# Gated linear attention reworked from 128-token pairs to single 64-token chunks: score tiles, level masks, state recurrence and output accumulation

A Trainium2 kernel in Tile, reviewed for correctness before it was run.

## The reference

~~~python
import jax
import jax.numpy as jnp
from jax import lax
import numpy as np
D_MODEL = 1024
BATCH = 1
SEQ = 1024
DEPTH = 1
CHUNK = 64
D_MIX = D_MODEL
RET_WIDTH = D_MIX // 2
RET_HEADS = 4
RET_DK = RET_WIDTH // RET_HEADS
RET_DV = RET_WIDTH // RET_HEADS
ROPE_BASE = 10000.0
GLA_WIDTH = D_MIX - RET_WIDTH
GLA_HEADS = 4
GLA_KEY_WIDTH = GLA_WIDTH // 2
GLA_DK = GLA_KEY_WIDTH // GLA_HEADS
GLA_DV = GLA_WIDTH // GLA_HEADS
GLA_GATE_RANK = 16
GLA_GATE_TAU = 16.0
D_FF = 4 * D_MODEL
LN_EPS = 1e-5
DEEPNORM_ALPHA = (2.0 * DEPTH) ** 0.25
DEEPNORM_BETA = (8.0 * DEPTH) ** -0.25
IN_SPLITS = (RET_WIDTH, RET_WIDTH, RET_WIDTH, RET_WIDTH,
             GLA_KEY_WIDTH, GLA_KEY_WIDTH, GLA_WIDTH, GLA_WIDTH, GLA_GATE_RANK)
D_IN_PROJ = sum(IN_SPLITS)
VALUE_SLOTS = (2, 6)
kernel_name = 'hybrid_retention_gla_deepnorm_adaln'
def _layer_norm(x, w=None, b=None):
    xf = x.astype(jnp.float32)
    mu = jnp.mean(xf, axis=-1, keepdims=True)
    var = jnp.mean(jnp.square(xf - mu), axis=-1, keepdims=True)
    y = (xf - mu) * lax.rsqrt(var + LN_EPS)
    if w is not None:
        y = y * w.astype(jnp.float32) + b.astype(jnp.float32)
    return y.astype(x.dtype)
def _head_norm(o, w, center):
    if center:
        o = o - jnp.mean(o, axis=-1, keepdims=True)
    o = o * lax.rsqrt(jnp.mean(jnp.square(o), axis=-1, keepdims=True) + LN_EPS)
    B, S, H, d = o.shape
    return o.reshape(B, S, H * d) * w.astype(jnp.float32)
def _rotary(x, pos):
    half = x.shape[-1] // 2
    inv = 1.0 / (ROPE_BASE ** jnp.linspace(0.0, 1.0, half, dtype=jnp.float32))
    ang = pos[:, None] * inv[None, :]
    cos = jnp.cos(ang)[:, None, :]
    sin = jnp.sin(ang)[:, None, :]
    x1, x2 = x[..., :half], x[..., half:]
    return jnp.concatenate([x1 * cos - x2 * sin, x2 * cos + x1 * sin], axis=-1)
def _retention(q, k, v):
    B, S, H, dk = q.shape
    dv = v.shape[-1]
    N = S // CHUNK
    log_gamma = jnp.log(1.0 - 2.0 ** (-5.0 - jnp.arange(H, dtype=jnp.float32)))
    pos = jnp.arange(S, dtype=jnp.float32)
    q = _rotary(q, pos) * (dk ** -0.5)
    k = _rotary(k, pos)
    qc = q.reshape(B, N, CHUNK, H, dk)
    kc = k.reshape(B, N, CHUNK, H, dk)
    vc = v.reshape(B, N, CHUNK, H, dv)
    idx = jnp.arange(CHUNK, dtype=jnp.float32)
    dist = jnp.abs(idx[:, None] - idx[None, :])
    intra_decay = jnp.exp(log_gamma[:, None, None] * dist)
    scores = jnp.einsum('bnchd,bnshd->bnhcs', qc, kc) * intra_decay
    o = jnp.einsum('bnhcs,bnshe->bnche', scores, vc)
    k_decay = jnp.exp(log_gamma[None, :] * (CHUNK - 1.0 - idx)[:, None])
    q_decay = jnp.exp(log_gamma[None, :] * (idx + 1.0)[:, None])
    chunk_decay = jnp.exp(log_gamma * CHUNK)[None, :, None, None]
    U = jnp.einsum('bnshd,bnshe->nbhde', kc * k_decay[:, :, None], vc)
    def step(R, U_i):
        return chunk_decay * R + U_i, R
    _, R_prev = lax.scan(step, jnp.zeros((B, H, dk, dv), jnp.float32), U)
    o = o + jnp.einsum('bnchd,nbhde->bnche', qc * q_decay[:, :, None], R_prev)
    return o.reshape(B, S, H, dv)
def _gla(q, k, v, log_a):
    B, S, H, dk = q.shape
    dv = v.shape[-1]
    N = S // CHUNK
    q = q * (dk ** -0.5)
    def to_chunks(t):
        return t.reshape(B, N, CHUNK, H, t.shape[-1]).transpose(1, 0, 2, 3, 4)
    def step(state, inp):
        qi, ki, vi, lai = inp
        b = jnp.cumsum(lai, axis=1)
        decay = jnp.exp(-jnp.abs(b[:, :, None] - b[:, None, :]))
        A = jnp.einsum('bthd,bshd,btshd->bhts', qi, ki, decay)
        o = jnp.einsum('bhts,bshe->bthe', A, vi)
        o = o + jnp.einsum('bthd,bhde->bthe', qi * jnp.exp(b), state)
        b_last = b[:, -1]
        new_state = jnp.exp(b_last)[..., None] * state + jnp.einsum(
            'bshd,bshe->bhde', ki * jnp.exp(b_last[:, None] - b), vi)
        return new_state, o
    _, o = lax.scan(step, jnp.zeros((B, H, dk, dv), jnp.float32),
                    (to_chunks(q), to_chunks(k), to_chunks(v), to_chunks(log_a)))
    return o.transpose(1, 0, 2, 3, 4).reshape(B, S, H, dv)
def _token_mixer(u, w_in, ret_norm_w, gla_gate_w, gla_gate_b, gla_norm_w, w_out):
    B, S, _ = u.shape
    proj = (u @ w_in).astype(jnp.float32)
    cuts = [int(v) for v in np.cumsum(IN_SPLITS)[:-1]]
    rq, rk, rv, rg, gq, gk, gv, gg, glr = jnp.split(proj, cuts, axis=-1)
    ro = _retention(rq.reshape(B, S, RET_HEADS, RET_DK),
                    rk.reshape(B, S, RET_HEADS, RET_DK),
                    rv.reshape(B, S, RET_HEADS, RET_DV))
    ro = _head_norm(ro, ret_norm_w, center=True) * jax.nn.silu(rg)
    gate_logit = glr @ gla_gate_w.astype(jnp.float32) + gla_gate_b.astype(jnp.float32)
    log_a = jax.nn.log_sigmoid(gate_logit) / GLA_GATE_TAU
    go = _gla(gq.reshape(B, S, GLA_HEADS, GLA_DK),
              gk.reshape(B, S, GLA_HEADS, GLA_DK),
              gv.reshape(B, S, GLA_HEADS, GLA_DV),
              log_a.reshape(B, S, GLA_HEADS, GLA_DK))
    go = _head_norm(go, gla_norm_w, center=False) * jax.nn.silu(gg)
    mixed = jnp.concatenate([ro, go], axis=-1).astype(u.dtype)
    return mixed @ w_out
def setup_inputs(seed: int = 0) -> dict:
    key = jax.random.key(seed)
    ks = jax.random.split(key, 16)
    nrm = jax.random.normal
    offs = np.concatenate([[0], np.cumsum(IN_SPLITS)])
    col_scale = np.ones((D_IN_PROJ,), np.float32)
    for slot in VALUE_SLOTS:
        col_scale[int(offs[slot]):int(offs[slot + 1])] = DEEPNORM_BETA
    return {
        'x': nrm(ks[0], (BATCH, SEQ, D_MODEL), jnp.float32),
        'c': nrm(ks[1], (BATCH, D_MODEL), jnp.float32),
        'w_ada': nrm(ks[2], (DEPTH, D_MODEL, 6 * D_MODEL), jnp.float32) * (0.5 * D_MODEL ** -0.5),
        'b_ada': 0.02 * nrm(ks[3], (DEPTH, 6 * D_MODEL), jnp.float32),
        'w_in': nrm(ks[4], (DEPTH, D_MODEL, D_IN_PROJ), jnp.float32) * (D_MODEL ** -0.5) * jnp.asarray(col_scale),
        'ret_norm_w': 1.0 + 0.02 * nrm(ks[5], (DEPTH, RET_WIDTH), jnp.float32),
        'gla_gate_w': nrm(ks[6], (DEPTH, GLA_GATE_RANK, GLA_KEY_WIDTH), jnp.float32) * (GLA_GATE_RANK ** -0.5),
        'gla_gate_b': 0.1 * nrm(ks[7], (DEPTH, GLA_KEY_WIDTH), jnp.float32),
        'gla_norm_w': 1.0 + 0.02 * nrm(ks[8], (DEPTH, GLA_WIDTH), jnp.float32),
        'w_out': nrm(ks[9], (DEPTH, D_MIX, D_MODEL), jnp.float32) * (D_MIX ** -0.5) * DEEPNORM_BETA,
        'ln1_w': 1.0 + 0.02 * nrm(ks[10], (DEPTH, D_MODEL), jnp.float32),
        'ln1_b': 0.02 * nrm(ks[11], (DEPTH, D_MODEL), jnp.float32),
        'w_ff1': nrm(ks[12], (DEPTH, D_MODEL, D_FF), jnp.float32) * (D_MODEL ** -0.5) * DEEPNORM_BETA,
        'w_ff2': nrm(ks[13], (DEPTH, D_FF, D_MODEL), jnp.float32) * (D_FF ** -0.5) * DEEPNORM_BETA,
        'ln2_w': 1.0 + 0.02 * nrm(ks[14], (DEPTH, D_MODEL), jnp.float32),
        'ln2_b': 0.02 * nrm(ks[15], (DEPTH, D_MODEL), jnp.float32),
    }
def reference(x, c, w_ada, b_ada, w_in, ret_norm_w, gla_gate_w, gla_gate_b, gla_norm_w,
              w_out, ln1_w, ln1_b, w_ff1, w_ff2, ln2_w, ln2_b):
    for l in range(DEPTH):
        mod = jax.nn.silu(c) @ w_ada[l] + b_ada[l]
        shift1, scale1, gate1, shift2, scale2, gate2 = jnp.split(mod, 6, axis=-1)
        u = _layer_norm(x) * (1.0 + scale1[:, None, :]) + shift1[:, None, :]
        m = _token_mixer(u, w_in[l], ret_norm_w[l], gla_gate_w[l], gla_gate_b[l],
                         gla_norm_w[l], w_out[l])
        x = _layer_norm(DEEPNORM_ALPHA * x + gate1[:, None, :] * m, ln1_w[l], ln1_b[l])
        u2 = _layer_norm(x) * (1.0 + scale2[:, None, :]) + shift2[:, None, :]
        f = jnp.square(jax.nn.relu(u2 @ w_ff1[l])) @ w_ff2[l]
        x = _layer_norm(DEEPNORM_ALPHA * x + gate2[:, None, :] * f, ln2_w[l], ln2_b[l])
    return x
_first_inputs = setup_inputs
def setup_inputs(seed=0):
    import zlib
    import numpy as np
    out = dict(_first_inputs(seed))
    spreads = {}
    factors = {'b_ada': 5.317,
     'ret_norm_w': 197.264,
     'gla_gate_w': 4.032,
     'gla_gate_b': 8.0,
     'gla_norm_w': 200.0,
     'ln1_w': 23.031,
     'ln1_b': 23.571,
     'ln2_w': 23.927,
     'ln2_b': 23.7,
     'w_ff1': 6.487,
     'w_ff2': 5.931}
    for name, (base, spread) in spreads.items():
        noise = np.random.default_rng([zlib.crc32(name.encode()), seed]).standard_normal(out[name].shape)
        drawn = base * np.exp(spread * noise) if base else spread * noise
        out[name] = jnp.asarray(drawn.astype(out[name].dtype))
    for name, factor in factors.items():
        out[name] = (out[name] * factor).astype(out[name].dtype)
    return out
_narrow_inputs = setup_inputs
def setup_inputs(seed=0):
    out = dict(_narrow_inputs(seed))
    wider = {'ret_norm_w': 4.21, 'gla_norm_w': 4.53, 'ln2_w': 3.31, 'ln2_b': 3.25}
    for name, times in wider.items():
        mean = out[name].mean()
        out[name] = (mean + times * (out[name] - mean)).astype(out[name].dtype)
    return out
_drawn_inputs = setup_inputs
def setup_inputs(seed=0):
    import zlib
    import numpy as np
    out = dict(_drawn_inputs(seed))
    spreads = {}
    factors = {}
    for name, (base, spread) in spreads.items():
        noise = np.random.default_rng([zlib.crc32(name.encode()), seed]).standard_normal(out[name].shape)
        drawn = base * np.exp(spread * noise) if base else spread * noise
        out[name] = jnp.asarray(drawn.astype(out[name].dtype))
    for name, factor in factors.items():
        out[name] = (out[name] * factor).astype(out[name].dtype)
    return out
~~~

## The kernel before

This version passed the check below.

Parts that the change does not touch are left out, as marked.

~~~python
from contextlib import ExitStack
import numpy as np
import concourse.bass as bass
import concourse.tile as tile
from concourse import mybir
from concourse._compat import with_exitstack
F32 = mybir.dt.float32
F32R = mybir.dt.float32r
I32 = mybir.dt.int32
U32 = mybir.dt.uint32
AF = mybir.ActivationFunctionType
ALU = mybir.AluOpType
P = 128
D = 1024
SEQ = 1024
NT = SEQ // P
NK = D // P
HALF = 512
CHUNK = 64
EPS = 1e-5
ALPHA = 2.0 ** 0.25
D_FF = 4096
NST = 6
NW = 16
NRAW = 15
NLATE = 6
S_U, L_U = 0.3, 0.3
S_A, L_A = 0.3, 0.3
S_B, L_B = 0.0, 0.2
S_R, L_R = 0.4, 0.4
C_ID = 0
C_TRI = 128
C_DEC = 256
C_QD = C_DEC + 512
C_M64 = C_QD + 512
C_LV = C_M64 + 128
LEVELS = (32, 16, 8, 4, 2, 1)
C_KD = C_LV + 128 * len(LEVELS)
C_N = C_KD + 4
O_RQ, O_RK, O_RV, O_RG, O_GQ, O_GK, O_GV, O_GG, O_GL = 0, 512, 1024, 1536, 2048, 2304, 2560, 3072, 3584
def shape_constants():
    half = 64
    inv = (1.0 / (np.float32(10000.0) ** np.linspace(0.0, 1.0, half, dtype=np.float32))).astype(np.float32)
    ang = np.arange(SEQ, dtype=np.float32)[None, :] * inv[:, None]
    cos = np.cos(ang.astype(np.float64)).astype(np.float32)
    sin = np.sin(ang.astype(np.float64)).astype(np.float32)
    cosT = np.concatenate([cos, cos], 0)
    sinT = np.concatenate([sin, -sin], 0)
    lg = np.log1p(-(2.0 ** (-5.0 - np.arange(4, dtype=np.float64))))
    i = np.arange(P)
    s, t = i[:, None], i[None, :]
    c = np.zeros((P, C_N), np.float32)
    c[:, C_ID:C_ID + P] = np.eye(P)
    c[:, C_TRI:C_TRI + P] = ((s <= t) & (s // CHUNK == t // CHUNK)) / 16.0
    for h in range(4):
        dec = np.exp(lg[h] * np.abs(s - t)) * (s // CHUNK <= t // CHUNK) * 128.0 ** -0.5
        c[:, C_DEC + P * h:C_DEC + P * (h + 1)] = dec
        c[:, C_QD + P * h:C_QD + P * (h + 1)] = (np.exp(lg[h] * (i + 1.0)) * 128.0 ** -0.5)[None, :]
        c[:, C_KD + h] = np.exp(lg[h] * (P - 1.0 - i))
    c[:, C_M64:C_M64 + P] = (s < 64) & (t >= 64)
    for n, h in enumerate(LEVELS):
        c[:, C_LV + P * n:C_LV + P * (n + 1)] = (s // (2 * h) == t // (2 * h)) & (s // h != t // h)
    gam = [float(np.exp(lg[h] * P)) for h in range(4)]
    return np.ascontiguousarray(cosT), np.ascontiguousarray(sinT), c, gam
@with_exitstack
def layer_kernel(ctx: ExitStack, tc, x, c, w_ada, b_ada, w_in, ret_norm_w, gla_gate_w, gla_gate_b,
                 gla_norm_w, w_out, ln1_w, ln1_b, w_ff1, w_ff2, ln2_w, ln2_b, cosT, sinT, cst, out, gam):
    nc = tc.nc
    V, A, G, T = nc.vector, nc.scalar, nc.gpsimd, nc.tensor
    cp = ctx.enter_context(tc.tile_pool(name="cp", bufs=1))
    sp = ctx.enter_context(tc.tile_pool(name="sp"))
    st = ctx.enter_context(tc.tile_pool(name="st"))
    sm = ctx.enter_context(tc.tile_pool(name="sm"))
    pj = ctx.enter_context(tc.tile_pool(name="pj", bufs=4, space=bass.MemoryType.PSUM))
    mx = ctx.enter_context(tc.tile_pool(name="mx", bufs=4, space=bass.MemoryType.PSUM))
    dr = ctx.enter_context(tc.tile_pool(name="dr", bufs=1, space=bass.MemoryType.DRAM))
    uid = [0]
    def nm(s):
        uid[0] += 1
        return f"{s}_{uid[0]}"
    TAGS = {n: (n, None) for n in ("x", "rope", "y", "xn", "x1n", "ub", "ut", "states", "xT")}
    TAGS.update({n: ("W", NW) for n in ("wh", "wl")})
    TAGS.update({n: (n, 4) for n in ("acc", "uf", "w1t")})
    TAGS.update({"xh": ("xh", 8), "w1h": ("op", 12), "w1l": ("op", 12)})
    for tag, names in (("u", ("uh", "ul")), ("o", ("oh", "ol")), ("b", ("uhp", "ulp")), ("m", ("m", "c")),
                       ("row", ("g1", "g2", "ln1_w", "ln1_b", "ln2_w", "ln2_b"))):
        TAGS.update({n: (tag, None) for n in names})
    def S(shape=(P, HALF), dt=F32, n="s"):
        tag, bufs = TAGS.get(n, ("S", None))
        return sp.tile(list(shape), dt, tag=tag, name=nm(n), bufs=bufs)
    def stage(shape=(P, HALF)):
        return st.tile(list(shape), F32, tag="st", name=nm("st"), bufs=NST)
    def raw(shape):
        return sp.tile(list(shape), F32, tag="raw", name=nm("raw"), bufs=NRAW)
    def pjt(shape=(P, HALF)):
        return pj.tile(list(shape), F32, tag="pj", name=nm("pj"))
    def mxt(shape=(P, HALF)):
        return mx.tile(list(shape), F32, tag="mx", name=nm("mx"))
    def small(n, tag, bufs=4):
        return sm.tile([P, n], F32, tag=tag, name=nm(tag))
    keep = cp.tile([P, HALF], F32, tag="keep", name="keep")
    nc.sync.dma_start(out=keep[:, :C_DEC], in_=cst[:, :C_DEC])
    ident = keep[:, C_ID:C_ID + P]
    tri = keep[:, C_TRI:C_TRI + P]
    ones, colT, sc, mod = [keep[:, a:b] for a, b in ((256, 384), (384, 448), (448, 456), (456, 488))]
    cst1 = cp.tile([P, C_N - C_DEC], F32, tag="cst1", name="cst1")
    def table(o, n=P):
        return keep[:, o:o + n] if o < C_DEC else cst1[:, o - C_DEC:o - C_DEC + n]
    eps = keep[:, 488:489]
    V.memset(ones, 1.0)
    V.memset(eps, EPS)
    aux = cp.tile([64, P], F32, tag="aux", name="aux")
# ... lines 113 to 116 left out
    gw = cp.tile([17, 256], F32, tag="gw", name="gw")
    nc.sync.dma_start(out=gw[0:16, :], in_=gla_gate_w[0])
    nc.sync.dma_start(out=gw[16:17, :], in_=gla_gate_b)
    axp = mxt()
    T.transpose(out=axp[:, :64], in_=aux, identity=ident[:64, :64])
    V.tensor_copy(out=colT, in_=axp[:, :64])
    A.activation(sc, colT[:, 48:56], AF.Silu)
    pick2 = cp.tile([P, 36], F32, tag="pick2", name="pick2")
    G.memset(pick2, 0.0)
    G.memset(pick2[:, 32:36:3], 1.0)
    for i in range(2):
        G.tensor_copy(out=pick2[:, 17 * i:17 * i + 15:2], in_=sc)
    def rsqrt(dst, var, n):
        v = small(n, f"rv{n}")
        y = small(n, f"ry{n}")
        t = small(n, f"rt{n}")
        V.tensor_scalar(out=v, in0=var, scalar1=EPS, scalar2=None, op0=ALU.add)
        V.tensor_scalar(out=y.bitcast(I32), in0=v.bitcast(I32), scalar1=-0.5, scalar2=float(0x5F3759DF),
                        op0=ALU.mult, op1=ALU.add)
        for i in range(3):
            V.scalar_tensor_tensor(out=t, in0=y, scalar=-0.5, in1=y, op0=ALU.mult, op1=ALU.mult)
            V.tensor_tensor(out=t, in0=t, in1=v, op=ALU.mult)
            V.scalar_tensor_tensor(out=dst if i == 2 else y, in0=t, scalar=1.5, in1=y, op0=ALU.add, op1=ALU.mult)
    def row_rsqrt(dst, var, n=1):
        v, y, t = small(n, f"qv{n}"), small(n, f"qy{n}"), small(n, f"qt{n}")
        A.activation(y, var, AF.Sqrt, bias=eps)
        V.tensor_scalar(out=v, in0=var, scalar1=EPS, scalar2=None, op0=ALU.add)
        yield
        V.reciprocal(out=y, in_=y)
        yield
        if n == 1:
            V.tensor_scalar(out=t, in0=y, scalar1=-0.5, scalar2=y, op0=ALU.mult, op1=ALU.mult)
            V.tensor_scalar(out=t, in0=t, scalar1=v, scalar2=None, op0=ALU.mult)
            yield
            V.tensor_scalar(out=dst, in0=t, scalar1=1.5, scalar2=y, op0=ALU.add, op1=ALU.mult)
            return
        V.scalar_tensor_tensor(out=t, in0=y, scalar=-0.5, in1=y, op0=ALU.mult, op1=ALU.mult)
        V.tensor_tensor(out=t, in0=t, in1=v, op=ALU.mult)
        yield
        V.scalar_tensor_tensor(out=dst, in0=t, scalar=1.5, in1=y, op0=ALU.add, op1=ALU.mult)
    def stats(parts, mv):
        bs = small(6 * len(parts), f"bs{len(parts)}")
        for i, a in enumerate(parts):
            V.bn_stats(out=bs[:, 6 * i:6 * i + 6], in_=a)
        V.bn_aggr(out=mv, in_=bs)
    def split(src, hi, lo, lo_eng=None):
        A.copy(out=hi, in_=src)
        (lo_eng or G).tensor_tensor(out=lo, in0=src, in1=hi.bitcast(F32), op=ALU.subtract)
    def mm3(ps, lh, ll, rh, rl, first, last, partial=False):
        T.matmul(ps, lhsT=lh, rhs=rh, start=first, stop=False, skip_group_check=partial)
        T.matmul(ps, lhsT=lh, rhs=rl, start=False, stop=False, skip_group_check=partial)
        T.matmul(ps, lhsT=ll, rhs=rh, start=False, stop=last, skip_group_check=partial)
    wa = w_ada[0].rearrange("(k p) c -> k p c", p=P)
    def ada_early():
        return st.tile([P, HALF], F32, tag="ada", name=nm("ada"), bufs=16)
    def ada_late():
        return st.tile([P, HALF], F32, tag="late", name=nm("ada"), bufs=NLATE)
    def ada_load(cols, get):
        ws = []
        for k in range(NK):
            w = get()
            nc.sync.dma_start(out=w, in_=wa[k, :, cols:cols + HALF])
            ws.append(w)
        return ws
    def ada_sum(ws, ks):
        acc = S(n="acc")
        for n, k in enumerate(ks):
            if n == 0:
                V.tensor_scalar(out=acc, in0=ws[k], scalar1=sc[:, k:k + 1], scalar2=None, op0=ALU.mult)
            else:
                V.scalar_tensor_tensor(out=acc, in0=ws[k], scalar=sc[:, k:k + 1], in1=acc, op0=ALU.mult, op1=ALU.add)
        return acc
    def ada_cols(cols, dst, plus):
        acc = ada_sum(ada_load(cols, ada_late), range(NK))
        yield
        pt = mxt()
        for j in range(4):
            T.matmul(pt[:, j:j + 1], lhsT=acc[:, j * P:(j + 1) * P], rhs=ones[:, 0:1], start=True, stop=True)
        b = cols // P
        V.scalar_tensor_tensor(out=dst, in0=pt[:, 0:4], scalar=plus, in1=colT[:, b:b + 4], op0=ALU.add, op1=ALU.add)
        yield
    def ada_first(b, shares):
        ps = mxt()
        todo = []
        for i, share in ((1, shares[0]), (0, shares[1])):
            ws = ada_load(1024 * i + HALF * b, ada_early)
            todo += [(pick2[:, 16 * i + 2 * k:16 * i + 2 * k + 2], ws[k]) for k in range(share)]
            if share < NK:
                todo.append((pick2[:, 32 + 2 * i:34 + 2 * i], ada_sum(ws, range(share, NK))))
        for n, (l, r) in enumerate(todo):
            yield T.matmul(ps[0:2, :], lhsT=l, rhs=r, start=n == 0, stop=n == len(todo) - 1)
        r = S(n="acc")
        A.copy(out=r[0:2, :], in_=ps[0:2, :])
        pt = mxt((P, 4, 2))
        for j in range(4):
            T.transpose(out=pt[:, j, :], in_=r[0:2, j * P:(j + 1) * P], identity=ident[0:2, 0:2])
        for i in range(2):
            V.scalar_tensor_tensor(out=mod[:, 8 * i + 4 * b:8 * i + 4 * b + 4], in0=pt[:, :, i], scalar=float(i),
                                   in1=colT[:, 8 * i + 4 * b:8 * i + 4 * b + 4], op0=ALU.add, op1=ALU.add)
    def ada_row(cols, dst):
        acc = ada_sum(ada_load(cols, ada_late), range(NK))
        yield
        ps = mxt()
        T.matmul(ps, lhsT=ones, rhs=acc, start=True, stop=True)
        br = ada_late()
        nc.sync.dma_start(out=br, in_=b_ada[0:1, cols:cols + HALF].partition_broadcast(P))
        V.tensor_tensor(out=dst, in0=ps, in1=br, op=ALU.add)
        yield
    pending = []
# ... lines 226 to 232 left out
    def load_x(h):
        xs = []
        for j in range(4):
            t = 4 * h + j
            pr = []
            for q in range(2):
                a = S(n="x")
                nc.sync.dma_start(out=a, in_=x[0, t * P:(t + 1) * P, q * HALF:(q + 1) * HALF])
                pr.append(a)
            xs.append(pr)
        return xs
    def ln_x(h, xs):
        mv = small(8, "mvx", bufs=2)
        for j in range(4):
            stats(xs[j], mv[:, 2 * j:2 * j + 2])
        mvv = mv.rearrange("p (j two) -> p j two", two=2)
        rs = small(4, "rsx", bufs=2)
        nb = small(4, "nbx", bufs=2)
        var = small(4, "varx", bufs=2)
        V.tensor_copy(out=var, in_=mvv[:, :, 1])
        for _ in row_rsqrt(rs, var, 4):
# ... lines 254 to 256 left out
        for q in range(2):
            for j in range(4):
                a = hs[j][q] = S(n="xh")
                if q == 0 and j % 2:
                    V.tensor_scalar(out=a, in0=xs[j][q], scalar1=rs[:, j:j + 1], scalar2=nb[:, j:j + 1],
                                    op0=ALU.mult, op1=ALU.add)
                else:
                    A.activation(a, xs[j][q], AF.Identity, bias=nb[:, j:j + 1], scale=rs[:, j:j + 1])
        for k in range(NK):
            ps = mxt()
            for j in range(4):
                T.transpose(out=ps[:, j * P:(j + 1) * P], in_=hs[j][k // 4][:, (k % 4) * P:(k % 4 + 1) * P],
                            identity=ident)
            xT[k][h] = S(n="xT")
            A.copy(out=xT[k][h], in_=ps)
    uh = [[None, None] for _ in range(NK)]
    ul = [[None, None] for _ in range(NK)]
    def modulate(k, h, src, sh, s1):
        u = S(n="uf")
        V.tensor_scalar(out=u, in0=src, scalar1=s1, scalar2=sh, op0=ALU.mult, op1=ALU.add)
        uh[k][h] = S(dt=F32R, n="uh")
        ul[k][h] = S(dt=F32R, n="ul")
        split(u, uh[k][h], ul[k][h], lo_eng=(V, G)[h])
    wi = w_in[0].rearrange("(k p) c -> p k c", p=P)
# ... lines 281 to 294 left out
    W = {}
    for kind in ("gqk0", "gqk1", "rqk0", "rqk1", "rqk2", "rqk3"):
        i = int(kind[3])
        for q, base in ((("gq", O_GQ), ("gk", O_GK)) if kind[0] == "g" else (("rq", O_RQ), ("rk", O_RK))):
            W[q, i] = [(base + P * i, P)], 4
    W["gv", 0] = [(O_GV, 256), (O_GL, 16)], 1
    W["gv", 1] = [(O_GV + 256, 256)], 2
    for i in range(2):
        W["rv", i] = [(O_RV + 256 * i, 256)], 2
        W["gg", i] = [(O_GG + 256 * i, 256)], 2
        W["rg", i] = [(O_RG + 256 * i, 256)], 2
    order = [("gq", 0), ("gk", 0), ("gq", 1), ("gv", 0), ("gk", 1), ("gv", 1), ("rv", 0), ("rq", 0), ("rk", 0),
             ("rq", 1), ("rk", 1), ("rv", 1), ("rq", 2), ("rk", 2), ("rq", 3), ("rk", 3),
             ("gg", 0), ("gg", 1), ("rg", 0), ("rg", 1)]
    loaded = {}
    def take(key, ahead=1):
        n = order.index(key)
        for u in order[:n + 1 + ahead]:
            if u not in loaded:
                loaded[u] = load_w(*W[u])
        return loaded[key]
    def begin(h, keys):
        for key in keys:
            w = take(key, 0)
            begun.setdefault(key, [None, None])[h] = ps = pjt() if key[1] == 0 else mxt()
            for k in range(4):
                mm3(ps, w[0][k], w[1][k], uh[k][h], ul[k][h], k == 0, False)
    begun = {}
    SHARES = ((8, 0), (6, 0))
    EARLY_KEYS = (("gq", 0), ("gk", 0), ("gq", 1))
# ... lines 325 to 327 left out
    xs = load_x(0)
    steps = ada_first(0, SHARES[0])
    for _ in range(SHARES[0][0]):
        i = next(steps)
    with tc.issue_after(i.ins):
        ln_x(0, xs)
    for _ in steps:
        pass
    modulate_all(0, 0)
# ... lines 337 to 358 left out
    def values(key):
        w = take(key)
        res = []
        for tp in range(4):
# ... lines 363 to 365 left out
            v = S((P, 2, 256), n="v")
            A.copy(out=v, in_=ps)
            res.append(v)
        return res
    def values_and_gate():
        w = take(("gv", 0))
        res, lr = [], []
        for tp in range(4):
            v = S((P, 2, 256), n="v")
            for j in range(2):
                ps = pjt((P, 272))
                token_major(w, 2 * tp + j, ps)
                A.copy(out=v[:, j, :], in_=ps[:, :256])
                g = small(16, "glr", bufs=8)
                V.tensor_copy(out=g, in_=ps[:, 256:])
                lr.append(g)
            res.append(v)
        return res, lr
    la = [None] * 4
    def gate_logits(lr):
        es = []
        for h in range(2):
            ps = mxt()
            for j in range(4):
                T.transpose(out=ps[:16, j * P:(j + 1) * P], in_=lr[4 * h + j], identity=ident)
            gT = sm.tile([32, HALF], F32, tag="gT", name=nm("gT"), bufs=1)
            V.memset(gT, 1.0)
            V.tensor_copy(out=gT[:16], in_=ps[:16])
            for tp in range(2):
                zp = mxt((P, 2, 256))
                for j in range(2):
                    o = (2 * tp + j) * P
                    T.matmul(zp[:, j, :], lhsT=gT[:17, o:o + P], rhs=gw, start=True, stop=True)
                e, l = S((P, 2, 256), n="e"), S((P, 2, 256), n="la")
                V.tensor_scalar(out=l, in0=zp, scalar1=0.0, scalar2=None, op0=ALU.min)
                V.scalar_tensor_tensor(out=e, in0=l, scalar=2.0, in1=zp, op0=ALU.mult, op1=ALU.subtract)
                es.append(e)
                la[2 * h + tp] = l
        for e in es:
            i = A.activation(e, e, AF.Exp)
        with tc.issue_after(i.ins):
            for n, e in enumerate(es):
                A.activation(e, e, AF.Ln, bias=1.0)
                V.tensor_tensor(out=la[n], in0=la[n], in1=e, op=ALU.subtract)
    gq = [[None, None], [None, None]]
    gk = [[None, None], [None, None]]
    def gla_qk(blk):
        for key, dst, s in (("gq", gq, 0.125), ("gk", gk, 1.0)):
            ps = feature_major((key, blk))
            for h in range(2):
                dst[blk][h] = S(n="gqk")
                A.activation(dst[blk][h], ps[h], AF.Copy, scale=s)
    gstate = [None, None]
    on = [[None, None] for _ in range(NK)]
    def gla_decays(blk, h):
        q, k = gq[blk][h], gk[blk][h]
        bp = mxt()
        for j in range(4):
            T.matmul(bp[:, j * P:(j + 1) * P], lhsT=la[2 * h + j // 2][:, j % 2, blk * P:(blk + 1) * P], rhs=tri,
                     start=True, stop=True)
        b, eb = S(n="b"), S(n="eb")
        A.copy(out=b, in_=bp)
        A.activation(eb, bp, AF.Exp)
        b3 = b.rearrange("p (n u) -> p n u", u=CHUNK)
        eb3 = eb.rearrange("p (n u) -> p n u", u=CHUNK)
        ek = S(n="ek")
        G.tensor_tensor(out=ek.rearrange("p (n u) -> p n u", u=CHUNK),
                        in0=b3[:, :, CHUNK - 1:CHUNK].broadcast_to([P, 8, CHUNK]), in1=b3, op=ALU.subtract)
        A.activation(ek, ek, AF.Exp)
        qB, kB = S(n="qB"), S(n="kB")
        V.tensor_tensor(out=qB, in0=q, in1=eb, op=ALU.mult)
        V.tensor_tensor(out=kB, in0=k, in1=ek, op=ALU.mult)
        return q, k, b, eb, qB, kB
    def gla(blk, h, gv, q, k, b, eb, qB, kB):
        am = [S(n="am"), S(n="am")]
        def scores(ka, qa, put):
            heads = [slice(64 * hd, 64 * hd + 64) for hd in range(2)]
            tiles = [slice(j * P, (j + 1) * P) for j in range(4)]
            pss = [mxt(), mxt()]
            for o in tiles:
                for hd in range(2):
                    T.matmul(pss[hd][:, o], lhsT=ka[heads[hd], o], rhs=qa[heads[hd], o], start=True, stop=True)
            for hd in range(2):
                put(am[hd].rearrange("p (j t) -> p j t", t=P), pss[hd].rearrange("p (j t) -> p j t", t=P))
        def cmask(o):
            return table(o).unsqueeze(1).broadcast_to([P, 4, P])
        def overlay(o):
            return lambda a, ps: V.copy_predicated(out=a, mask=cmask(o).bitcast(U32), data=ps)
        scores(kB, qB, lambda a, ps: V.tensor_tensor(out=a, in0=ps, in1=cmask(C_M64), op=ALU.mult))
        scores(k, q, overlay(C_ID))
        for n, u in enumerate(LEVELS):
            e = S(n="E")
            bv = b.rearrange("p (n u) -> p n u", u=2 * u)
            ev = e.rearrange("p (n u) -> p n u", u=2 * u)
            nb = HALF // (2 * u)
            ref = bv[:, :, u - 1:u].broadcast_to([P, nb, u])
            G.tensor_tensor(out=ev[:, :, :u], in0=ref, in1=bv[:, :, :u], op=ALU.subtract)
            G.tensor_tensor(out=ev[:, :, u:], in0=bv[:, :, u:], in1=ref, op=ALU.subtract)
            A.activation(e, e, AF.Exp)
            qe, ke = S(n="qe"), S(n="ke")
            V.tensor_tensor(out=qe, in0=q, in1=e, op=ALU.mult)
            V.tensor_tensor(out=ke, in0=k, in1=e, op=ALU.mult)
            scores(ke, qe, overlay(C_LV + P * n))
        eb4 = eb.rearrange("p (j c u) -> p j c u", c=2, u=CHUNK)
        qI, kI = S(n="qI"), S(n="kI")
        for src, dst, c0 in ((qB, qI, 0), (kB, kI, 1)):
            s4 = src.rearrange("p (j c u) -> p j c u", c=2, u=CHUNK)
            d4 = dst.rearrange("p (j c u) -> p j c u", c=2, u=CHUNK)
            G.tensor_copy(out=d4[:, :, c0, :], in_=s4[:, :, c0, :])
            G.tensor_tensor(out=d4[:, :, 1 - c0, :], in0=s4[:, :, 1 - c0, :],
                            in1=eb4[:, :, c0, CHUNK - 1:CHUNK].broadcast_to([P, 4, CHUNK]), op=ALU.mult)
        dt = small(4, "gdt", bufs=4)
        G.tensor_tensor(out=dt, in0=eb4[:, :, 0, CHUNK - 1], in1=eb4[:, :, 1, CHUNK - 1], op=ALU.mult)
        kp = mxt()
        for j in range(4):
            T.transpose(out=kp[:, j * P:(j + 1) * P], in_=kI[:, j * P:(j + 1) * P], identity=ident)
        kt = S(n="kt")
        A.copy(out=kt, in_=kp)
        steps = range(4 if h == 0 else 3)
        before = [gstate[blk]]
        up = mxt((P, 4, P))
        for j in steps:
            vt = gv[2 * h + j // 2][:, j % 2, :]
            for hd in range(2):
                T.matmul(up[64 * hd:64 * hd + 64, j, :], lhsT=kt[:, j * P + 64 * hd:j * P + 64 * hd + 64],
                         rhs=vt[:, hd * P:(hd + 1) * P], start=True, stop=True)
        states = S((P, 4, P), n="states")
        for j in steps:
            if before[j] is None:
                V.tensor_copy(out=states[:, j, :], in_=up[:, j, :])
            else:
                V.scalar_tensor_tensor(out=states[:, j, :], in0=before[j], scalar=dt[:, j:j + 1], in1=up[:, j, :],
                                       op0=ALU.mult, op1=ALU.add)
            before.append(states[:, j, :])
        gstate[blk] = before[-1]
        op = [mxt((P, 4, P)), mxt((P, 4, P))]
        with_state = [j for j in range(4) if before[j] is not None]
        for j in with_state:
            o = slice(j * P, (j + 1) * P)
            for hd in range(2):
                r = slice(64 * hd, 64 * hd + 64)
                T.matmul(op[hd][:, j, :], lhsT=qI[r, o], rhs=before[j][r, :], start=j == with_state[0], stop=False,
                         skip_group_check=True)
        for hd in range(2):
            for j in range(4):
                o = slice(j * P, (j + 1) * P)
                vt = gv[2 * h + j // 2][:, j % 2, :]
                T.matmul(op[hd][:, j, :], lhsT=am[hd][:, o], rhs=vt[:, hd * P:(hd + 1) * P], start=False, stop=j == 3,
                         skip_group_check=True)
        for hd in range(2):
            sq = S((P, 4, P), n="sq")
            A.activation(sq, op[hd], AF.Square, scale=128.0 ** -0.5)
            ms, rs = small(4, "ms"), small(4, "grs")
            V.tensor_reduce(out=ms, in_=sq, axis=mybir.AxisListType.X, op=ALU.add)
            rsqrt(rs, ms, 4)
            g = S((P, 4, P), n="go")
            V.tensor_tensor(out=g, in0=op[hd], in1=rs.unsqueeze(2).broadcast_to([P, 4, P]), op=ALU.mult)
            on[4 + 2 * blk + hd][h] = g
    rstate = [None] * 4
    cs = []
    def load_rope():
        for src in (cosT, sinT):
            for h in range(2):
                a = S(n="rope")
                nc.sync.dma_start(out=a, in_=src[:, h * HALF:(h + 1) * HALF])
                cs.append(a)
    def retention_qk(hd):
        res = [[], []]
        for key in ("rq", "rk"):
            pss = feature_major((key, hd))
            for h, ps in enumerate(pss):
                p, t1, t2 = S(n="p"), S(n="t1"), S(n="t2")
                A.copy(out=p, in_=ps)
                V.tensor_tensor(out=t1, in0=p, in1=cs[h], op=ALU.mult)
                V.tensor_tensor(out=t2[0:64], in0=p[64:128], in1=cs[2 + h][64:128], op=ALU.mult)
                V.tensor_tensor(out=t2[64:128], in0=p[0:64], in1=cs[2 + h][0:64], op=ALU.mult)
                G.tensor_tensor(out=t1, in0=t1, in1=t2, op=ALU.add)
                res[h].append(t1)
                if key == "rq":
                    qd = S(n="qd")
                    G.tensor_tensor(out=qd.rearrange("p (j t) -> p j t", t=P), in0=t1.rearrange("p (j t) -> p j t", t=P),
                                    in1=table(C_QD + P * hd).unsqueeze(1).broadcast_to([P, 4, P]), op=ALU.mult)
                    res[h].append(qd)
        return res
    def retention(hd, h, q, qd, k, rv):
        ps, kp = mxt((P, 4, P)), mxt()
        for j in range(4):
            o = slice(j * P, (j + 1) * P)
            T.matmul(ps[:, j, :], lhsT=k[:, o], rhs=q[:, o], start=True, stop=True)
            T.transpose(out=kp[:, o], in_=k[:, o], identity=ident)
        s = S((P, 4, P), n="rs")
        V.tensor_tensor(out=s, in0=ps,
                        in1=table(C_DEC + P * hd).unsqueeze(1).broadcast_to([P, 4, P]),
                        op=ALU.mult)
        kt = S(n="rkt")
        A.activation(kt, kp, AF.Copy, scale=table(C_KD + hd, 1))
        steps = range(4 if h == 0 else 3)
        before = [rstate[hd]]
        up = mxt((P, 4, P))
        def ve(j):
            return rv[2 * h + j // 2][:, j % 2, (hd % 2) * P:(hd % 2 + 1) * P]
        for j in steps:
            T.matmul(up[:, j, :], lhsT=kt[:, j * P:(j + 1) * P], rhs=ve(j), start=True, stop=True)
        states = S((P, 4, P), n="states")
        for j in steps:
            if before[j] is None:
                V.tensor_copy(out=states[:, j, :], in_=up[:, j, :])
            else:
                V.scalar_tensor_tensor(out=states[:, j, :], in0=before[j], scalar=gam[hd], in1=up[:, j, :],
                                       op0=ALU.mult, op1=ALU.add)
            before.append(states[:, j, :])
        rstate[hd] = before[-1]
        op = mxt((P, 4, P))
        mv = small(8, "rmv")
        for j in range(4):
            o = slice(j * P, (j + 1) * P)
            if before[j] is not None:
                T.matmul(op[:, j, :], lhsT=qd[:, o], rhs=before[j], start=True, stop=False)
            T.matmul(op[:, j, :], lhsT=s[:, j, :], rhs=ve(j), start=before[j] is None, stop=True)
        for j in range(4):
            stats([op[:, j, :]], mv[:, 2 * j:2 * j + 2])
        mvv = mv.rearrange("p (j two) -> p j two", two=2)
        var, rs = small(4, "rvar"), small(4, "rrs")
        V.tensor_copy(out=var, in_=mvv[:, :, 1])
        rsqrt(rs, var, 4)
        r = S((P, 4, P), n="ro")
        for j in range(4):
            V.tensor_scalar(out=r[:, j, :], in0=op[:, j, :], scalar1=mv[:, 2 * j:2 * j + 1], scalar2=rs[:, j:j + 1],
                            op0=ALU.subtract, op1=ALU.mult)
        on[hd][h] = r
    mh = [[None, None] for _ in range(NK)]
    ml = [[None, None] for _ in range(NK)]
    mixed = []
    def transpose_mixed():
        while mixed:
            kb, h, ms, i = mixed.pop(0)
            tp_ = mxt()
            for j in range(4):
                T.transpose(out=tp_[:, j * P:(j + 1) * P], in_=ms[j // 2][:, j % 2, i, :], identity=ident)
            mh[kb][h], ml[kb][h] = S(dt=F32R, n="mh"), S(dt=F32R, n="ml")
            split(tp_, mh[kb][h], ml[kb][h], lo_eng=V)
    def gates(kind, pr):
        w = take((("rg", "gg")[kind], pr))
        for h in range(2):
            ms = []
            for tp in range(2):
# ... lines 612 to 617 left out
                for i in range(2):
                    V.tensor_tensor(out=m[:, :, i, :], in0=g[:, :, i, :],
                                    in1=on[4 * kind + 2 * pr + i][h][:, 2 * tp:2 * tp + 2, :], op=ALU.mult)
                ms.append(m)
                if tp == 0:
                    transpose_mixed()
# ... lines 624 to 637 left out
    d = gla_decays(0, 1)
    gv1 = values(("gv", 1))
    ada(ada_cols(3072, mod[:, 16:20], 0.0))
    gla(0, 1, gv0, *d)
# ... lines 642 to 669 left out
    OUT_ORDER = (4, 5, 6, 7, 0, 1, 2, 3)
    def load_out():
        for k in OUT_ORDER:
            for q in range(2):
                w = stage()
                nc.sync.dma_start(out=w, in_=w_out[0, k * P:(k + 1) * P, q * HALF:(q + 1) * HALF])
                V.scalar_tensor_tensor(out=w, in0=w, scalar=colT[:, 56 + k:57 + k], in1=g1[q],
                                       op0=ALU.mult, op1=ALU.mult)
                oh[k][q], ol[k][q] = S(dt=F32R, n="oh"), S(dt=F32R, n="ol")
                split(w, oh[k][q], ol[k][q], lo_eng=(G, V)[q])
    def bcast_rows(name, src):
        r = rowt(name)
        for q in range(2):
            nc.sync.dma_start(out=r[q], in_=src[0:1, q * HALF:(q + 1) * HALF].partition_broadcast(P))
    load_out()
    gates(0, 1)
    x1d = [[None, None] for _ in range(NT)]
    def normed(parts):
        mv, rs, nb = small(2, "mv"), small(1, "rs1"), small(1, "nb1")
        stats(parts, mv)
        for _ in row_rsqrt(rs, mv[:, 1:2]):
# ... lines 691 to 693 left out
        for a in parts:
            r = S(n="x1n")
            A.activation(r, a, AF.Identity, bias=nb, scale=rs)
            res.append(r)
        return res
    def out_part(t, q):
        h, o = t // 4, slice((t % 4) * P, (t % 4 + 1) * P)
        xr = stage()
        ld = nc.sync.dma_start(out=xr, in_=x[0, t * P:(t + 1) * P, q * HALF:(q + 1) * HALF])
# ... lines 703 to 705 left out
        y = S(n="y")
        V.scalar_tensor_tensor(out=y, in0=xr, scalar=ALPHA, in1=ps, op0=ALU.mult, op1=ALU.add)
        return y, ld
    def norm_stats(parts):
        mv, rs = small(2, "mv"), small(1, "rs1")
        stats(parts, mv)
        for _ in row_rsqrt(rs, mv[:, 1:2]):
            pass
        return mv[:, 0:1], rs
    def affine(src, mean, rs, w, b, q):
        r = S(n="xn")
        if q == 0:
            nb = small(1, "nb1")
            V.tensor_scalar(out=nb, in0=mean, scalar1=-1.0, scalar2=rs, op0=ALU.mult, op1=ALU.mult)
            A.activation(r, src, AF.Identity, bias=nb, scale=rs)
            G.tensor_tensor(out=r, in0=r, in1=w, op=ALU.mult)
            G.tensor_tensor(out=r, in0=r, in1=b, op=ALU.add)
        else:
            V.scalar_tensor_tensor(out=r, in0=src, scalar=mean, in1=w, op0=ALU.subtract, op1=ALU.mult)
            V.scalar_tensor_tensor(out=r, in0=r, scalar=rs, in1=b, op0=ALU.mult, op1=ALU.add)
        return r
    def first_norm(t, ys):
        mean, rs = norm_stats(ys)
        xn = [affine(ys[q], mean, rs, row["ln1_w"][q], row["ln1_b"][q], q) for q in range(2)]
        for q in range(2):
            x1d[t][q] = dr.tile([P, HALF], F32, tag=f"x1d{t}_{q}", name=nm("x1d"))
# ... lines 732 to 734 left out
    def u2_half(h, xs):
        for k in range(NK):
            ps = mxt()
            for j in range(4):
                T.transpose(out=ps[:, j * P:(j + 1) * P], in_=xs[j][k // 4][:, (k % 4) * P:(k % 4 + 1) * P],
                            identity=ident)
            ub[k][h] = S(n="ub")
            if k % 2:
                A.activation(ub[k][h], ps, AF.Identity, bias=mod[:, 16 + k:17 + k], scale=mod[:, 24 + k:25 + k])
            else:
                V.tensor_scalar(out=ub[k][h], in0=ps, scalar1=mod[:, 24 + k:25 + k], scalar2=mod[:, 16 + k:17 + k],
                                op0=ALU.mult, op1=ALU.add)
    ORDER = (1, 2, 5, 6, 7, 3, 4)
    LEFT = {1: (0, 0), 2: (0, 1), 4: (1, 1), 5: (ALU.add, (1, 0), (1, 1), None), 6: (ALU.subtract, 5, (0, 0), 5),
            7: (ALU.subtract, (0, 0), (1, 0), (1, 0)), 3: (ALU.subtract, (0, 1), 6, (0, 1))}
    RIGHT = {1: (0, 0), 2: (1, 0), 3: (1, 1), 5: (ALU.subtract, (0, 1), (0, 0), None), 6: (ALU.subtract, (1, 1), 5, 5),
             7: (ALU.subtract, (1, 1), (0, 1), (0, 1)), 4: (ALU.subtract, (1, 0), 6, (1, 0))}
    turn = [0]
    def pick(share):
# ... lines 754 to 757 left out
        return V
    def term(rules, i, blocks, new, share):
        rule = rules[i]
        if len(rule) == 2:
# ... lines 762 to 766 left out
        return res
    def operand(src, new, share):
        hi, lo = new("h"), new("l")
        split(src, hi, lo, lo_eng=pick(share))
        return hi, lo
    NC = 8
    SETS = [(0, 1), (2, 3, 4, 5, 10), (11, 12, 13, 14, 15), (6, 7, 8, 9)]
    LAST = SETS[-1]
# ... lines 775 to 803 left out
    def keep_hidden(g, i, v):
        parts = operand(v, lambda s: S(dt=F32R, n="k" + s), 0) if g in LAST else (v,)
        hid[g, i] = []
        for n, p in enumerate(parts):
            d = dr.tile([P, HALF], F32, tag=f"h{g}_{i}_{n}", name=nm("hid"))
# ... lines 809 to 811 left out
    LEFT2 = {i: r if len(r) == 2 or i == 7 else r[:3] + (None,) for i, r in LEFT.items()}
    def hidden(c, hh, th, f, v, src=None):
        A.activation(v, v if src is None else src, AF.Relu)
        A.activation(v, v, AF.Square)
# ... lines 816 to 879 left out
    LAST_ORDER = (1, 2, 5, 6, 3, 7, 4)
    INTO = {1: (0, 0), 2: (0, 0), 6: (0, 1), 5: (1, 1), 7: (1, 1), 3: (0, 1), 4: (1, 0)}
    FIRST_USE = {1: (0, 0), 2: (1, 0), 5: (0, 1), 6: (1, 1)}
# ... lines 883 to 1026 left out
    BEFORE = {2: (0, 0), 3: (0, 1), 7: (1, 1), 4: (1, 0)}
# ... lines 1028 to 1059 left out
_INS = ['x', 'c', 'w_ada', 'b_ada', 'w_in', 'ret_norm_w', 'gla_gate_w', 'gla_gate_b', 'gla_norm_w', 'w_out',
        'ln1_w', 'ln1_b', 'w_ff1', 'w_ff2', 'ln2_w', 'ln2_b']
def kernel(**inputs):
# ... lines 1063 to 1069 left out
    for name, a in named:
        arrays[f"in_{name}"] = a
        args.append(nc.dram_tensor(f"in_{name}", a.shape, mybir.dt.from_np(a.dtype), kind="ExternalInput").ap())
    args.append(nc.dram_tensor("out_0", (1, SEQ, D), F32, kind="ExternalOutput").ap())
# ... lines 1074 to 1078 left out
~~~

## The change

The GLA stage previously handled two 64-token chunks as one 128-wide tile, which needed a cross-chunk mask and rescaled copies of the queries and keys. This version works on one chunk at a time. Scores become 64x64 blocks placed on 64x64 tiles of the PE array, the recurrent state advances once per chunk using `eb` at the chunk's last column, and the inter-chunk term uses `qB` and `kB` directly. The `C_M64` table, `qI`, `kI` and `dt` disappear, the level masks halve in width, and a second `states` tile and a second `up` bank are added.

~~~diff
--- before.py
+++ after.py
@@ -31,12 +31,11 @@
 C_ID = 0
 C_TRI = 128
 C_DEC = 256
 C_QD = C_DEC + 512
-C_M64 = C_QD + 512
-C_LV = C_M64 + 128
+C_LV = C_QD + 512
 LEVELS = (32, 16, 8, 4, 2, 1)
-C_KD = C_LV + 128 * len(LEVELS)
+C_KD = C_LV + CHUNK * len(LEVELS)
 C_N = C_KD + 4
 O_RQ, O_RK, O_RV, O_RG, O_GQ, O_GK, O_GV, O_GG, O_GL = 0, 512, 1024, 1536, 2048, 2304, 2560, 3072, 3584
 def shape_constants():
     half = 64
@@ -56,11 +55,11 @@
         dec = np.exp(lg[h] * np.abs(s - t)) * (s // CHUNK <= t // CHUNK) * 128.0 ** -0.5
         c[:, C_DEC + P * h:C_DEC + P * (h + 1)] = dec
         c[:, C_QD + P * h:C_QD + P * (h + 1)] = (np.exp(lg[h] * (i + 1.0)) * 128.0 ** -0.5)[None, :]
         c[:, C_KD + h] = np.exp(lg[h] * (P - 1.0 - i))
-    c[:, C_M64:C_M64 + P] = (s < 64) & (t >= 64)
+    s, t = s % CHUNK, t[:, :CHUNK]
     for n, h in enumerate(LEVELS):
-        c[:, C_LV + P * n:C_LV + P * (n + 1)] = (s // (2 * h) == t // (2 * h)) & (s // h != t // h)
+        c[:, C_LV + CHUNK * n:C_LV + CHUNK * (n + 1)] = (s // (2 * h) == t // (2 * h)) & (s // h != t // h)
     gam = [float(np.exp(lg[h] * P)) for h in range(4)]
     return np.ascontiguousarray(cosT), np.ascontiguousarray(sinT), c, gam
 @with_exitstack
 def layer_kernel(ctx: ExitStack, tc, x, c, w_ada, b_ada, w_in, ret_norm_w, gla_gate_w, gla_gate_b,
@@ -436,24 +435,26 @@
         V.tensor_tensor(out=qB, in0=q, in1=eb, op=ALU.mult)
         V.tensor_tensor(out=kB, in0=k, in1=ek, op=ALU.mult)
         return q, k, b, eb, qB, kB
     def gla(blk, h, gv, q, k, b, eb, qB, kB):
-        am = [S(n="am"), S(n="am")]
+        am = S((P, 2, 4, CHUNK), n="am")
+        rows = [slice(CHUNK * i, CHUNK * i + CHUNK) for i in range(2)]
+        def cols(n):
+            return slice(CHUNK * n, CHUNK * n + CHUNK)
         def scores(ka, qa, put):
-            heads = [slice(64 * hd, 64 * hd + 64) for hd in range(2)]
-            tiles = [slice(j * P, (j + 1) * P) for j in range(4)]
             pss = [mxt(), mxt()]
-            for o in tiles:
+            for j in range(4):
                 for hd in range(2):
-                    T.matmul(pss[hd][:, o], lhsT=ka[heads[hd], o], rhs=qa[heads[hd], o], start=True, stop=True)
+                    for ch in range(2):
+                        o = cols(2 * j + ch)
+                        T.matmul(pss[hd][rows[ch], cols(j)], lhsT=ka[rows[hd], o], rhs=qa[rows[hd], o], start=True,
+                                 stop=True)
             for hd in range(2):
-                put(am[hd].rearrange("p (j t) -> p j t", t=P), pss[hd].rearrange("p (j t) -> p j t", t=P))
-        def cmask(o):
-            return table(o).unsqueeze(1).broadcast_to([P, 4, P])
+                put(am[:, hd], pss[hd][:, :4 * CHUNK].rearrange("p (j t) -> p j t", t=CHUNK))
         def overlay(o):
-            return lambda a, ps: V.copy_predicated(out=a, mask=cmask(o).bitcast(U32), data=ps)
-        scores(kB, qB, lambda a, ps: V.tensor_tensor(out=a, in0=ps, in1=cmask(C_M64), op=ALU.mult))
-        scores(k, q, overlay(C_ID))
+            m = table(o, CHUNK).unsqueeze(1).broadcast_to([P, 4, CHUNK]).bitcast(U32)
+            return lambda a, ps: V.copy_predicated(out=a, mask=m, data=ps)
+        scores(k, q, lambda a, ps: A.copy(out=a, in_=ps))
         for n, u in enumerate(LEVELS):
             e = S(n="E")
             bv = b.rearrange("p (n u) -> p n u", u=2 * u)
             ev = e.rearrange("p (n u) -> p n u", u=2 * u)
@@ -464,55 +465,45 @@
             A.activation(e, e, AF.Exp)
             qe, ke = S(n="qe"), S(n="ke")
             V.tensor_tensor(out=qe, in0=q, in1=e, op=ALU.mult)
             V.tensor_tensor(out=ke, in0=k, in1=e, op=ALU.mult)
-            scores(ke, qe, overlay(C_LV + P * n))
-        eb4 = eb.rearrange("p (j c u) -> p j c u", c=2, u=CHUNK)
-        qI, kI = S(n="qI"), S(n="kI")
-        for src, dst, c0 in ((qB, qI, 0), (kB, kI, 1)):
-            s4 = src.rearrange("p (j c u) -> p j c u", c=2, u=CHUNK)
-            d4 = dst.rearrange("p (j c u) -> p j c u", c=2, u=CHUNK)
-            G.tensor_copy(out=d4[:, :, c0, :], in_=s4[:, :, c0, :])
-            G.tensor_tensor(out=d4[:, :, 1 - c0, :], in0=s4[:, :, 1 - c0, :],
-                            in1=eb4[:, :, c0, CHUNK - 1:CHUNK].broadcast_to([P, 4, CHUNK]), op=ALU.mult)
-        dt = small(4, "gdt", bufs=4)
-        G.tensor_tensor(out=dt, in0=eb4[:, :, 0, CHUNK - 1], in1=eb4[:, :, 1, CHUNK - 1], op=ALU.mult)
+            scores(ke, qe, overlay(C_LV + CHUNK * n))
         kp = mxt()
         for j in range(4):
-            T.transpose(out=kp[:, j * P:(j + 1) * P], in_=kI[:, j * P:(j + 1) * P], identity=ident)
+            T.transpose(out=kp[:, j * P:(j + 1) * P], in_=kB[:, j * P:(j + 1) * P], identity=ident)
         kt = S(n="kt")
         A.copy(out=kt, in_=kp)
-        steps = range(4 if h == 0 else 3)
+        def ve(j, hd, ch):
+            return gv[2 * h + j // 2][rows[ch], j % 2, hd * P:(hd + 1) * P]
+        steps = range(8 if h == 0 else 7)
         before = [gstate[blk]]
-        up = mxt((P, 4, P))
-        for j in steps:
-            vt = gv[2 * h + j // 2][:, j % 2, :]
+        up = [mxt((P, 4, P)), mxt((P, 4, P))]
+        for n in steps:
+            j, ch = n // 2, n % 2
             for hd in range(2):
-                T.matmul(up[64 * hd:64 * hd + 64, j, :], lhsT=kt[:, j * P + 64 * hd:j * P + 64 * hd + 64],
-                         rhs=vt[:, hd * P:(hd + 1) * P], start=True, stop=True)
-        states = S((P, 4, P), n="states")
-        for j in steps:
-            if before[j] is None:
-                V.tensor_copy(out=states[:, j, :], in_=up[:, j, :])
+                T.matmul(up[ch][rows[hd], j, :], lhsT=kt[rows[ch], j * P + CHUNK * hd:j * P + CHUNK * hd + CHUNK],
+                         rhs=ve(j, hd, ch), start=True, stop=True)
+        states = [S((P, 4, P), n="states"), S((P, 4, P), n="states")]
+        for n in steps:
+            new, u = states[n // 4][:, n % 4, :], up[n % 2][:, n // 2, :]
+            if before[n] is None:
+                V.tensor_copy(out=new, in_=u)
             else:
-                V.scalar_tensor_tensor(out=states[:, j, :], in0=before[j], scalar=dt[:, j:j + 1], in1=up[:, j, :],
-                                       op0=ALU.mult, op1=ALU.add)
-            before.append(states[:, j, :])
+                V.scalar_tensor_tensor(out=new, in0=before[n], scalar=eb[:, CHUNK * n + CHUNK - 1:CHUNK * n + CHUNK],
+                                       in1=u, op0=ALU.mult, op1=ALU.add)
+            before.append(new)
         gstate[blk] = before[-1]
         op = [mxt((P, 4, P)), mxt((P, 4, P))]
-        with_state = [j for j in range(4) if before[j] is not None]
-        for j in with_state:
-            o = slice(j * P, (j + 1) * P)
+        with_state = [n for n in range(8) if before[n] is not None]
+        for n in with_state:
             for hd in range(2):
-                r = slice(64 * hd, 64 * hd + 64)
-                T.matmul(op[hd][:, j, :], lhsT=qI[r, o], rhs=before[j][r, :], start=j == with_state[0], stop=False,
-                         skip_group_check=True)
+                T.matmul(op[hd][rows[n % 2], n // 2, :], lhsT=qB[rows[hd], cols(n)], rhs=before[n][rows[hd], :],
+                         start=n in with_state[:2], stop=False, skip_group_check=True)
         for hd in range(2):
             for j in range(4):
-                o = slice(j * P, (j + 1) * P)
-                vt = gv[2 * h + j // 2][:, j % 2, :]
-                T.matmul(op[hd][:, j, :], lhsT=am[hd][:, o], rhs=vt[:, hd * P:(hd + 1) * P], start=False, stop=j == 3,
-                         skip_group_check=True)
+                for ch in range(2):
+                    T.matmul(op[hd][rows[ch], j, :], lhsT=am[rows[ch], hd, j, :], rhs=ve(j, hd, ch), start=False,
+                             stop=j == 3, skip_group_check=True)
         for hd in range(2):
             sq = S((P, 4, P), n="sq")
             A.activation(sq, op[hd], AF.Square, scale=128.0 ** -0.5)
             ms, rs = small(4, "ms"), small(4, "grs")
~~~

## The check

The check is the build for the chip, then a run in the instruction-level simulator with its race detector on. The run must end, and the outputs must be finite and agree with the reference within bounds. The ways it can end:

A. it passes
B. a data race: two accesses to the same memory (SBUF, PSUM or DRAM) that nothing orders, a PSUM bank conflict among them
C. a semaphore race: a wait that different increments can meet, or an increment or clear that is not ordered with a wait and can change what the wait sees
D. deadlock or hang: instructions wait on each other for ever, whether the build finds the cycle, the simulator stops, or the run times out
E. NaN or inf turns up in an output or on the way
F. wrong values: finite, but they differ from the reference by more than the check allows
G. a read of memory that was never written or still holds another tile's data, or an access out of bounds
H. the build refuses the kernel: no space, an operand or instruction that the hardware rules do not allow, or a check of the builder such as low-precision accumulation
I. the chip stops the program with an error

## The review, before the run

**PSUM written-bits in `op` (least trusted).** Each `op[hd]` is one bank whose two 64-partition halves are accumulated separately, with `start=n in with_state[:2]`.
- For h=0, `with_state` is 1..7, so the starts are n=1 (partitions 64–127, j=0) and n=2 (partitions 0–63, j=1). For h=1 they are n=0 and n=1. Each half gets exactly one start, and it is the first state matmul in that half.
- The Trainium skill's PSUM page says a first matmul clears bits over its 2 KiB bank, only on the quadrants it writes. The n=2 start therefore leaves n=1's bits alone.
- Chunk 0 of h=0 has no state term. Its `am` matmul finds bits cleared by n=2 and overwrites. All other `am` matmuls add.
- The `am` matmuls must stay behind the starts. Tile orders same-bank accesses within a tensor. The old code had the same need: its j=0 `am` product followed a start at j=1.

**Row tiles sharing a bank.** The same page warns about different row tiles writing one bank × quadrant together.
- `pss[hd]` is written only from row tile `rows[hd]`, and `up[ch]` only from `rows[ch]`.
- State matmuls into `op[hd]` come from row tile `hd`.
- The `am` matmuls go (0,0) and (64,64), so one bank is shared but the quadrants differ.
- At the hand-over, n=7 hd=0 uses (0,64) into `op[0]`. The `am` matmul at (64,64) into the same quadrants comes after n=7 hd=1 on that same subarray. PE order covers it.

**Matmul legality.** Every `lhsT`/`rhs` pair starts at the same partition: `ka`/`qa` at `rows[hd]`, `kt`/`ve` at `rows[ch]`, `qB`/`before[n]` at `rows[hd]`, `am`/`ve` at `rows[ch]`. Starts are 0 or 64, K=M=64, N is 64 or 128. The old code used row and column offsets separately; combining them is a legal 64x64 tile.

**PSUM slots (`mx`, 4).** The first-write order is `kp`, `up[0]`, `up[1]`, `op[0]`, `op[1]`.
- `kp` is freed by the `kt` copy.
- The scan on V reads `up` and needs no later PSUM tile, so `up` always drains.
- Even with only two free slots there is no cycle.

**SBUF.** `am` goes from two 512-column tiles to one, `qI` and `kI` vanish, and `states` gains one tile per call. At h=1 three `states` tiles are live: the old second tile and two new ones. `cst1` shrinks from 1924 to 1412 columns, exactly one 2 KiB tile. Pressure does not rise overall, though how `bufs=None` tags are sized is not visible.

**Uninitialised reads.**
- `scores` writes all 128 partitions of columns 0–255, and `put` reads only `:4 * CHUNK`.
- The initial `A.copy` fills all of `am[:, hd]` before any `copy_predicated`.
- For h=1, `range(7)` leaves `up[1][:, 3]` and `states[1][:, 3]` unwritten, and nothing reads them. `before` then has 8 entries, enough for n=0..7.

**Masks.** With `s % CHUNK` and `t[:, :CHUNK]`, levels 32..1 cover every off-diagonal pair of a 64x64 block exactly once. The diagonal keeps the raw k·q. No diagonal mask is needed, because every other entry is overwritten. `C_KD` = 1280+384 = 1664 and `C_N` = 1668, so the offsets agree.

**Recurrence.** The new state is `eb[:, 64n+63]` times the old state plus kBᵀv, and the output adds `qB` times the state before chunk n. This matches the reference step. `kt[rows[ch], j*P + CHUNK*hd ...]` picks chunk tokens and head features correctly. The state carried to h=1 is the one after chunk 7. Exponents stay non-positive.

**Ordering between engines.** All `up` writes precede the scan in the program, and all `op` writes precede the Square. Tile's waits cover both, and there is no manual semaphore.

Chances: A 0.82, B 0.04, C 0.01, D 0.03, E 0.01, F 0.04, G 0.01, H 0.03, I 0.01.

Forecast: A.

## The result

The version failed with a data race.

~~~text
PsumBankConflict: PSUM bank conflict (core 0): PE WRITE(mx_368_1503) and the earlier PE WRITE(mx_368_1503) both use PSUM bank 4, partitions 64-95, and nothing orders them: the earlier instruction is PE instruction #733 and engine PE is only synchronized with PE instructions through #709. PSUM collision: two Tensor Engine matmuls from different row tiles (stationary operands at SBUF partitions 0 and 64, tiling mode 64x64) write the same PSUM bank quadrant (partitions 64-127 and 64-127) without ordering. The PE array runs different row tiles of one tiling mode concurrently; on trn2 this is NRT error 1004 (PSUM_COLLISION) at 4 or more fp32 columns per matmul and silently wrong sums at 1-2 columns. Order the two with a semaphore wait, or put them on different banks. (neuron-cc's scheduler fences such pairs, in a pass concourse does not run; Tile serializes the accesses to each PSUM bank.)
Prior Instruction I-1517 :  PE Matmult wait:S[DVE_49]>=189 out=[dt.float32@mx_368_1503_set+33152:[[512, 64], [1, 128]]] in=[dt.float32@states_367_1494_set+256:[[512, 64], [1, 128]], dt.float32@qB_286_1115_set+448:[[512, 64], [1, 64]]] start_tensor_calc=False stop_tensor_calc=False tile_size=(64, 64) tile_position=(0, 64) 
Current Instruction I-1520 :  PE Matmult out=[dt.float32@mx_368_1503_set+32768:[[512, 64], [1, 128]]] in=[dt.float32@v_246_819_set+32768:[[512, 64], [1, 128]], dt.float32@am_329_1279_set+32768:[[512, 64], [1, 64]]] start_tensor_calc=False stop_tensor_calc=False tile_size=(64, 64) tile_position=(64, 64) 
~~~

## The repair

A later version passed the same check. Against the failing version:

~~~diff
--- before.py
+++ after.py
@@ -494,21 +494,22 @@
         gstate[blk] = before[-1]
         op = [mxt((P, 4, P)), mxt((P, 4, P))]
         with_state = [n for n in range(8) if before[n] is not None]
         for n in with_state:
             for hd in range(2):
                 T.matmul(op[hd][rows[n % 2], n // 2, :], lhsT=qB[rows[hd], cols(n)], rhs=before[n][rows[hd], :],
                          start=n in with_state[:2], stop=False, skip_group_check=True)
         for hd in range(2):
             for j in range(4):
-                for ch in range(2):
-                    T.matmul(op[hd][rows[ch], j, :], lhsT=am[rows[ch], hd, j, :], rhs=ve(j, hd, ch), start=False,
-                             stop=j == 3, skip_group_check=True)
+                for t in range(0, CHUNK, 32):
+                    for ch in range(2):
+                        T.matmul(op[hd][CHUNK * ch + t:CHUNK * ch + t + 32, j, :], lhsT=am[rows[ch], hd, j, t:t + 32],
+                                 rhs=ve(j, hd, ch), start=False, stop=j == 3, skip_group_check=True)
         for hd in range(2):
             sq = S((P, 4, P), n="sq")
             A.activation(sq, op[hd], AF.Square, scale=128.0 ** -0.5)
             ms, rs = small(4, "ms"), small(4, "grs")
             V.tensor_reduce(out=ms, in_=sq, axis=mybir.AxisListType.X, op=ALU.add)
             rsqrt(rs, ms, 4)
             g = S((P, 4, P), n="go")
             V.tensor_tensor(out=g, in0=op[hd], in1=rs.unsqueeze(2).broadcast_to([P, 4, P]), op=ALU.mult)
             on[4 + 2 * blk + hd][h] = g
~~~

## Why

**The pair, decoded from the message.** A tile of shape `(P, 4, P)` has 512 columns per partition.
- The prior instruction writes `+33152`. That is 64·512 + 384, so partitions 64–127 and slot j = 3.
- Its operand `qB` at `+448` is column 64·7, so n = 7. It starts at partition 0, so hd = 0. `states` at `+256` is slot 2, which is where the step n = 6 puts `before[7]`.
- The prior instruction is therefore the state matmul for n = 7, hd = 0, into `op[0]`, at `tile_position=(0, 64)`.
- The current instruction writes `+32768`, so partition 64 and j = 0. It reads `am` at `+32768` (partition 64, hd = 0, j = 0) and `v` at `+32768`.
- It is the `am` matmul for hd = 0, j = 0, ch = 1, into `op[0]`, at `tile_position=(64, 64)`.

**The lines at fault.** The state loop takes its row tile from the head: `lhsT=qB[rows[hd], cols(n)]`, with output `op[hd][rows[n % 2], n // 2, :]`. Row tile 0 therefore writes both halves of `op[0]`, and row tile 64 writes both halves of `op[1]`.

The `am` loop takes its row tile from the chunk: `lhsT=am[rows[ch], hd, j, :]`, with output `op[hd][rows[ch], j, :]`. Partitions 64–127 of `op[0]` are thus written first from row tile 0, then from row tile 64. Both are `tile_size=(64, 64)`, and the tool says row tiles of one tiling mode run concurrently.

**The order of events.** After n = 7, hd = 0 the code issues n = 7, hd = 1 (into `op[1]`), then `am` hd = 0, j = 0, ch = 0, then the reported matmul. The tool finds nothing that orders the pair. The current instruction is printed without a wait, and PE was synchronised only through #709 while the prior one is #733. The columns written differ (j = 3 and j = 0), but the bank and partition quadrants are the same, and those are what the check compares.

By the same lines, `op[1]` changes row tile on partitions 0–63, from 64 to 0. The run stopped before showing whether that pair would also be reported.

**Why the earlier version was clean.** Its `am` product had a 128-row `lhsT=am[hd][:, o]`, while its state product had 64 rows. The hand-over fell between two tile sizes, not between two row tiles of one mode.

**The repair.** The added `for t in range(0, CHUNK, 32)` cuts each `am` matmul to 32 output partitions, with outputs starting at 0, 32, 64 and 96. A start at 32 or 96 needs a 32-wide column tile, so the `am` phase should run with a (64, 32) tile size. That size is inferred, because no later instruction is printed.

The repair writes no wait in the code and changes no bank. The first `am` write to partitions 64–95 is still the third PE matmul after n = 7, hd = 0. Distance and order in the code are therefore unchanged, which leaves the change of tile size as the likely reason that the report is gone; the waits that Tile put into the passing build are not printed. Inside the repaired loop, row tile 0 writes only partitions 0–63 and row tile 64 only 64–127.

The message offers two remedies, a semaphore wait or different banks, and the repair's code writes neither. Whether the chip keeps a (64, 64) matmul from overlapping a (64, 32) one is not settled here. The checker accepts it, and it accepted a mode change at the same place in the earlier version. Placing `t` outside `ch` keeps the two row tiles alternating, and nothing shown says it is needed.

The masks, `C_KD` and `start=n in with_state[:2]` have no part in this fault. Both reported matmuls carry `start_tensor_calc=False`.

## On a chip

It may do harm: the Trainium skill's PSUM page reports, as measured, that TensorE writes from different row tiles of one tiling mode into one bank and quadrant raise error 1004 at four or more fp32 columns, and these matmuls write 128. Whether this exact pair overlaps in time, with the n = 7, hd = 1 matmul issued between them on tile (64, 64), is shown by nothing here.

## The review in hindsight

The review found the exact pair and then dismissed it: "At the hand-over, n=7 hd=0 uses (0,64) into `op[0]`. The `am` matmul at (64,64) into the same quadrants comes after n=7 hd=1 on that same subarray. PE order covers it." It took issue order on one subarray as ordering against a different one. The check does not count that as ordering between row tiles of one tiling mode; whether it would hold on a chip is not settled here.

Just above, the review had repeated the rule that different row tiles must not write one bank and quadrant together. It applied that rule inside each phase and made an exception at the boundary. Its sentence "Tile orders same-bank accesses within a tensor" was used for the written-bits, where issue order on PE is what counts; it could not have been carried over to the row tiles, since the reported instruction carries no wait.

The code would have shown the fault. In the state loop the row tile comes from `rows[hd]`, in the `am` loop from `rows[ch]`. Both use K = M = 64, hence one tiling mode, and no other engine's work stands between the loops. The removed line with `lhsT=am[hd][:, o]` used 128 rows, which points to what had kept the phases apart. B got 0.04.

## What to carry to other kernels

When matmuls are cut to smaller PE tiles, list for every PSUM bank and quadrant the row tile of each writer, taken from the start partition of `lhsT`, across phase boundaries as well as inside each loop. If two writers of one tiling mode have different row tiles, program order on PE is not accepted as ordering, even where their columns differ. Use a semaphore wait or different banks, as the tool says. Giving one phase another tile size passed the check here, but no chip run is shown for it.
